# A change to a kernel

A Trainium2 kernel in Tile for eight cores. Each change is traced through the code before it is run; then its result is given, and at the end why.

## The inputs

From the reference program:

~~~python
D_MODEL = 1024
BATCH = 1
SEQ = 1024
DEPTH = 1
CHUNK = 64
HEAD_DIM = 64
D_MIX = D_MODEL
ROPE_THETA = 10000.0
NORM_EPS = 1e-6
SUBLN_EPS = 1e-5
NEG_INF = -1e30
SWA_WIDTH = D_MIX // 2
SWA_HEADS = SWA_WIDTH // HEAD_DIM
SWA_KV_HEADS = 2
SWA_GROUP = SWA_HEADS // SWA_KV_HEADS
SWA_WINDOW = 128
SWA_WINDOW_CHUNKS = SWA_WINDOW // CHUNK
DIFF_WIDTH = D_MIX - SWA_WIDTH
DIFF_HEADS = DIFF_WIDTH // (2 * HEAD_DIM)
Q_BLOCK = 128
Q_A = SWA_HEADS * HEAD_DIM
K_A = SWA_KV_HEADS * HEAD_DIM
V_A = SWA_KV_HEADS * HEAD_DIM
G_A = SWA_WIDTH
Q_B = DIFF_HEADS * 2 * HEAD_DIM
K_B = DIFF_HEADS * 2 * HEAD_DIM
V_B = DIFF_HEADS * 2 * HEAD_DIM
G_B = DIFF_WIDTH
IN_COLS = [Q_A, K_A, V_A, G_A, Q_B, K_B, V_B, G_B]
SPLITS = [int(v) for v in np.cumsum(IN_COLS)[:-1]]
D_IN = int(sum(IN_COLS))
kernel_name = "hymba_swa_sink_diffattn_gated_trunk"
_drawn_inputs = setup_float32
def setup_float32(seed: int = 0) -> dict:
    key = jax.random.key(0)
    ks = jax.random.split(key, 12)
    f32 = jnp.float32
    x = jax.random.normal(ks[0], (BATCH, SEQ, D_MODEL), f32)
    norm_w = 1.0 + 0.02 * jax.random.normal(ks[1], (DEPTH, D_MODEL), f32)
    w_in = jax.random.normal(ks[2], (DEPTH, D_MODEL, D_IN), f32) * D_MODEL ** -0.5
    sinks = 0.5 * jax.random.normal(ks[3], (DEPTH, SWA_HEADS), f32)
    lambda_q1 = 0.1 * jax.random.normal(ks[4], (DEPTH, HEAD_DIM), f32)
    lambda_k1 = 0.1 * jax.random.normal(ks[5], (DEPTH, HEAD_DIM), f32)
    lambda_q2 = 0.1 * jax.random.normal(ks[6], (DEPTH, HEAD_DIM), f32)
    lambda_k2 = 0.1 * jax.random.normal(ks[7], (DEPTH, HEAD_DIM), f32)
    subln_w = 1.0 + 0.02 * jax.random.normal(ks[8], (DEPTH, 2 * HEAD_DIM), f32)
    w_o = jax.random.normal(ks[9], (DEPTH, D_MIX, D_MODEL), f32) * D_MIX ** -0.5
    final_norm_w = 1.0 + 0.02 * jax.random.normal(ks[10], (D_MODEL,), f32)
    return {"x": x, "norm_w": norm_w, "w_in": w_in, "sinks": sinks,
            "lambda_q1": lambda_q1, "lambda_k1": lambda_k1,
            "lambda_q2": lambda_q2, "lambda_k2": lambda_k2,
            "subln_w": subln_w, "w_o": w_o, "final_norm_w": final_norm_w}
def setup_float32(seed=0):
    import zlib
    import numpy as np
    out = dict(_drawn_inputs(seed))
    spreads = {}
    factors = {'norm_w': 3.843,
     'sinks': 64.0,
     'lambda_k1': 5.688,
     'lambda_q2': 6.038,
     'subln_w': 25.096,
     'final_norm_w': 8.493}
    for name, (base, spread) in spreads.items():
        noise = np.random.default_rng([zlib.crc32(name.encode()), seed]).standard_normal(out[name].shape)
        drawn = base * np.exp(spread * noise) if base else spread * noise
        out[name] = __import__('jax').numpy.asarray(drawn.astype(out[name].dtype))
    for name, factor in factors.items():
        out[name] = (out[name] * factor).astype(out[name].dtype)
    return out
def setup_inputs():
    return {k: jnp.asarray(v).astype(jnp.bfloat16) for k, v in setup_float32(0).items()}
~~~

## The kernel

This version passes the check below.

~~~python
import numpy as np
import ml_dtypes
from concourse import mybir
import concourse.bass as bass
from concourse.libnrt import get_dma_mask_from_physical, logical_to_physical_core_id
F32 = mybir.dt.float32
BF = mybir.dt.bfloat16
AF = mybir.ActivationFunctionType
ALU = mybir.AluOpType
AX = mybir.AxisListType
POOL = mybir.EngineType.Pool
G8 = [list(range(8))]
D, S = 1024, 1024
QK, VB, QA, KVA, GG = 0, 512, 768, 1024, 1152
WC = 1664
def input_shard_spec():
    return {"x": (None, ("core_b", "hbm"), None)}
def _rope_table():
    pos = np.arange(S, dtype=np.float32)
    inv = (1.0 / (np.float32(10000.0) ** (np.arange(0, 64, 2, dtype=np.float32) / np.float32(64)))).astype(np.float32)
    f = pos[:, None] * inv[None, :]
    return np.concatenate([np.cos(f), np.sin(f)], axis=1).astype(np.float32)
def _consts():
    eye = np.eye(128, dtype=np.float32)
    mk = np.zeros((128, 128), np.float32)
    mk[:64, 64:] = -1e30
    return np.concatenate([eye, -eye, mk, mk.T], axis=1).astype(ml_dtypes.bfloat16)
def _halo_mask():
    m = np.zeros((8, 2, 128), np.float32)
    m[0, :, 64:] = -1e30
    m[4, :, 64:] = -1e30
    return m.reshape(8, 256).astype(ml_dtypes.bfloat16)
def kernel(tc, ins, outs):
    nc = tc.nc
    x, w, wo, out = ins["x"][0], ins["w_in"][0], ins["w_o"][0], outs[0][0]
    rope_d = nc.inline_tensor(_rope_table(), name="rope_tab")
    const_d = nc.inline_tensor(_consts(), name="const_tab")
    hmask_d = nc.inline_tensor(_halo_mask(), name="hmask_tab")
    with tc.sbuf_pool(name="sb", bufs=1) as sb, tc.sbuf_pool(name="wk", bufs=3) as wk, \
            tc.psum_pool(name="ps", bufs=1) as ps:
        def T(shape, dt, name):
            return sb.tile(shape, dt, name=name)
        BUFS = {"s": 2, "st": 2, "mm": 4}
        def bank(name, shape=None, dt=F32, tag="mm"):
            return ps.tile(shape or [128, 512], dt, name=name, tag=tag, bufs=BUFS[tag])
        qk_r = [T([128, 4, 192], BF, f"qk_r{f}") for f in range(2)]
        v_r = T([128, 4, 2, 130], BF, "v_r")
        kvc = [T([128, 130], BF, f"kvc{f}") for f in range(2)]
        pm = [T([128, 512], BF, f"pm{f}") for f in range(2)]
        ob = [T([128, 4, 128], BF, f"ob{f}") for f in range(2)]
        ev = [T([128, 2, 512], BF, f"ev{i}") for i in range(8)]
        shared = [t[:] for t in qk_r + [v_r, kvc[0]] + pm + ob + ev]
        with tc.collective(replica_groups=G8, shared_outs=shared, sems=16) as cc, tc.manual_schedule():
            sem = list(cc.sems)
            def arms():
                for arm in tc.SwitchCoreId(engines=[POOL], n=128):
                    me, base = arm.logical % 8, arm.logical - arm.logical % 8
                    ph = [logical_to_physical_core_id(base + r, arm.node_id_4) for r in range(8)]
                    def send(r, dst, src, s):
                        cc.remote_dma(dst, src, remote_sem=s, pid=ph[r] % 8, routing_id=arm.pa.rid,
                                      dma_engine_mask=get_dma_mask_from_physical(ph[me], ph[r]))
                    yield me, me % 4, me // 4, send
            ld = nc.sync.dma_start
            xo = [T([128, D], BF, f"xo{f}") for f in range(2)]
            for f in range(2):
                ld(out=xo[f][:], in_=x[f * 128:(f + 1) * 128, :])
            cst = T([128, 512], BF, "cst")
            nw8 = T([8, 128], BF, "nw8")
            nc.scalar.dma_start(out=nw8[:], in_=ins["norm_w"][0].rearrange("(k p) -> k p", p=128))
            nc.scalar.dma_start(out=cst[:], in_=const_d[:, :])
            ident, nident, mqk, mkq = (cst[:, j * 128:(j + 1) * 128] for j in range(4))
            pid = nc.sync.partition_id()
            ra = pid % 4
            cb = pid // 4
            wt = T([128, 8, WC], BF, "wt")
            def wload(dst, n, src, k0, k1):
                return ld(out=wt[:, k0:k1, dst:dst + n], in_=w[k0 * 128:k1 * 128, src].rearrange("(k p) c -> p k c", p=128))
            for k in range(0, 8, 4):
                wload(QK, 256, bass.ds(cb * 256 + 1280, 256), k, k + 4)
                wload(QK + 256, 256, bass.ds(cb * 256 + 1792, 256), k, k + 4)
                if k == 0:
                    rp = T([128, 2, 64], F32, "rp")
                    ld(out=rp[:], in_=rope_d[bass.ds(ra * 256, 256), :].rearrange("(f p) c -> p f c", f=2))
            wload(VB, 256, bass.ds(cb * 256 + 2304, 256), 0, 8)
            wload(QA, 256, bass.ds(cb * 256, 256), 0, 8)
            wload(KVA, 64, bass.ds(cb * 64 + 512, 64), 0, 8)
            wload(KVA + 64, 64, bass.ds(cb * 64 + 640, 64), 0, 8)
            hmask = T([1, 256], BF, "hmask")
            ld(out=hmask[:], in_=hmask_d[bass.ds(pid, 1), :])
            sinks = T([128, 4], BF, "sinks")
            ld(out=sinks[:], in_=ins["sinks"][0:1, bass.ds(cb * 4, 4)].partition_broadcast(128))
            wot = T([128, 8, 1024], BF, "wot")
            subw = T([128, 128], BF, "subw")
            lamt = T([128, 4, 64], BF, "lamt")
            xres = T([128, 2, 512], BF, "xres")
            fnw = T([128, 512], BF, "fnw")
            def late_loads(after):
                g = wload(GG, 256, bass.ds(cb * 256 + 768, 256), 0, 8)
                tc.add_manual_dep(g.ins, after.ins.name, mybir.DependencyInfo(mybir.DependencyClass.Sync, mybir.DependencyReason.DATA), reason="exchange first")
                wload(GG + 256, 256, bass.ds(cb * 256 + 2816, 256), 0, 8)
                ld(out=subw[:], in_=ins["subln_w"][0:1, :].partition_broadcast(128))
                for j, nm in enumerate(["lambda_q1", "lambda_q2", "lambda_k1", "lambda_k2"]):
                    ld(out=lamt[:, j, :], in_=ins[nm][0:1, :].partition_broadcast(128))
                ld(out=wot[:, 0:4, :], in_=wo[0:512, :].rearrange("(k p) c -> p k c", p=128))
                for h in range(2):
                    ld(out=xres[h * 64:(h + 1) * 64, :, :], in_=x.rearrange("(f q) c -> q f c", f=2)[bass.ds(cb * 64, 64), :, h * 512:(h + 1) * 512])
                ld(out=wot[:, 4:8, :], in_=wo[512:1024, :].rearrange("(k p) c -> p k c", p=128))
                for h in range(2):
                    ld(out=fnw[h * 64:(h + 1) * 64, :], in_=ins["final_norm_w"][:].unsqueeze(0)[:, h * 512:(h + 1) * 512].partition_broadcast(64))
            warm = T([128, 512], BF, "warm")
            nc.vector.memset(warm[:], 0.0)
            mhalf = T([128, 4], F32, "mhalf")
            nc.gpsimd.memset(mhalf[:], -0.5)
            ones = T([1, 64], BF, "ones")
            nc.gpsimd.memset(ones[:], 1.0)
            a2v = T([128, 2, 2, 130], BF, "a2v")
            nc.gpsimd.memset(a2v[:, :, :, 128:130], 1.0)
            a2q = [T([128, 4, 192], BF, f"a2q{f}") for f in range(2)]
            kvn = [T([128, 130], BF, f"kvn{f}") for f in range(2)]
            for f in range(2):
                nc.gpsimd.memset(a2q[f][:, :, 64:65], 0.0)
                nc.gpsimd.memset(kvn[f][:, 128:130], 1.0)
            for t in ev:
                nc.gpsimd.memset(t[:].rearrange("p b c -> p (b c)").bitcast(F32), 0.0)
            def rsq(a, n):
                nc.gpsimd.tensor_tensor(out=a, in0=a, in1=mhalf[:, 0:n], op=ALU.pow)
            def warmup(n):
                p = bank("warmp")
                for _ in range(n):
                    nc.tensor.matmul(p[:], lhsT=warm[:, 0:128], rhs=warm[:], start=True, stop=True)
            warmup(7)
            nwp = bank("nwp", [128, 8], BF)
            nc.tensor.transpose(nwp[:], nw8[:], ident[0:8, 0:8])
            nwT = T([128, 8], F32, "nwT")
            nc.vector.tensor_copy(out=nwT[:], in_=nwp[:])
            hT = [T([128, 8, 128], BF, f"hT{f}") for f in range(2)]
            r_o, r2, rt_o = [], [], []
            for f in range(2):
                ss = T([128, 1], F32, f"ss{f}")
                r = T([128, 1], F32, f"r{f}")
                junk = wk.tile([128, D], BF, name="junk")
                nc.scalar.activation(out=junk[:], in_=xo[f][:], func=AF.Square, accum_out=ss[:])
                nc.gpsimd.tensor_scalar(out=r[:], in0=ss[:], scalar1=1.0 / D, scalar2=1e-6, op0=ALU.mult, op1=ALU.add)
                rsq(r[:], 1)
                r_o.append(r)
                tp = bank(f"xT{f}", [128, 8, 128], BF, "s")
                for k in range(8):
                    nc.tensor.transpose(tp[:, k, :], xo[f][:, k * 128:(k + 1) * 128], ident)
                for c in range(2):
                    nc.vector.tensor_tensor(out=hT[f][:, 4 * c:4 * c + 4], in0=tp[:, 4 * c:4 * c + 4, :],
                                            in1=nwT[:, 4 * c:4 * c + 4].unsqueeze(2).to_broadcast([128, 4, 128]), op=ALU.mult)
            warmup(3)
            for f in range(2):
                t = T([128, 96], F32, f"rt{f}")
                nc.vector.tensor_scalar(out=t[:, 0:64], in0=rp[:, f, :], scalar1=r_o[f][:], scalar2=None, op0=ALU.mult)
                nc.vector.tensor_scalar(out=t[:, 64:96], in0=rp[:, f, 32:64], scalar1=r_o[f][:], scalar2=-1.0, op0=ALU.mult, op1=ALU.mult)
                rt_o.append(t)
            def rope(p, nh, t):
                pv = p.rearrange("p (h z d) -> p h z d", h=nh, z=2)
                A = wk.tile([128, 8, 2, 32], F32, name="ropeA")
                B = wk.tile([128, 8, 2, 32], F32, name="ropeB")
                nc.vector.tensor_tensor(out=A[:, 0:nh], in0=pv, in1=t[:, 0:32].unsqueeze(1).unsqueeze(1).to_broadcast([128, nh, 2, 32]), op=ALU.mult)
                for z in range(2):
                    s3 = (t[:, 64:96] if z == 0 else t[:, 32:64]).unsqueeze(1).to_broadcast([128, nh, 32])
                    nc.vector.tensor_tensor(out=B[:, 0:nh, z, :], in0=pv[:, :, 1 - z, :], in1=s3, op=ALU.mult)
                return A[:].rearrange("p h z d -> p h (z d)"), B[:].rearrange("p h z d -> p h (z d)")
            def proj(out_, f, c0, n, ks=range(8)):
                for k in ks:
                    nc.tensor.matmul(out_, lhsT=hT[f][:, k, :], rhs=wt[:, k, c0:c0 + n], start=(k == 0), stop=(k == 7))
            for f in range(2):
                t = T([128, 2], F32, f"r2_{f}")
                nc.gpsimd.tensor_scalar(out=t[:, 0:1], in0=r_o[f][:], scalar1=0.5, scalar2=None, op0=ALU.mult)
                nc.gpsimd.tensor_scalar(out=t[:, 1:2], in0=r_o[f][:], scalar1=0.4, scalar2=None, op0=ALU.mult)
                r2.append(t)
            m2 = T([128, 128], F32, "m2")
            for c in range(2):
                nc.gpsimd.tensor_tensor(out=m2[:, c * 64:(c + 1) * 64], in0=ident[:, 0:64], in1=ident[:, 64:128], op=ALU.add)
            pqk = [bank(f"pqk{f}", tag="st") for f in range(2)]
            for ks in (range(0, 4), range(4, 8)):
                for f in range(2):
                    proj(pqk[f][:], f, QK, 512, ks)
            pv_ = [bank(f"pv{f}", [128, 256]) for f in range(2)]
            for f in range(2):
                proj(pv_[f][:], f, VB, 256)
            qf = [T([128, 4, 64], F32, f"qf{f}") for f in range(2)]
            for f in range(2):
                A, B = rope(pqk[f][:], 8, rt_o[f])
                qh, ql, kh = (a2q[f][:, :, c:c + 64] for c in (0, 64, 128))
                nc.vector.tensor_tensor(out=qf[f][:], in0=A[:, 0:4], in1=B[:, 0:4], op=ALU.add)
                nc.gpsimd.tensor_tensor(out=kh, in0=A[:, 4:8], in1=B[:, 4:8], op=ALU.add)
                nc.scalar.copy(out=qh, in_=qf[f][:])
                last = (nc.gpsimd if f == 0 else nc.vector).tensor_tensor(out=ql[:, :, 1:64], in0=qf[f][:, :, 1:64], in1=qh[:, :, 1:64], op=ALU.subtract)
                for me, a, b, send in arms():
                    for j in range(4):
                        send(4 * b + j, qk_r[f][:, a, :], a2q[f][:, j, :], sem[f])
                cc.wait_inc(sem[f], 64, acquire=[qk_r[f][:]])
                if f == 0:
                    for g in range(2):
                        nc.scalar.activation(out=a2v[:, :, g, 0:128], in_=pv_[g][:].rearrange("p (h d) -> p h d", h=2), func=AF.Copy, scale=r_o[g][:])
            for me, a, b, send in arms():
                for j in range(4):
                    send(4 * b + j, v_r[:, a, :, :], a2v[:, j // 2, :, :], sem[2])
            cc.wait_inc(sem[2], 64, acquire=[v_r[:]])
            late_loads(last)
            sk32 = T([128, 4], F32, "sk32")
            sk8 = T([128, 4], F32, "sk8")
            nc.gpsimd.tensor_copy(out=sk32[:], in_=sinks[:])
            nc.gpsimd.tensor_scalar(out=sk8[:], in0=sinks[:], scalar1=8.0, scalar2=None, op0=ALU.mult)
            qa = [T([128, 4, 64], BF, f"qa{f}") for f in range(2)]
            def swa_proj(f):
                pq = bank(f"pqa{f}", [128, 384])
                proj(pq[:], f, QA, 384)
                A, B = rope(pq[:, 0:320], 5, rt_o[f])
                nc.gpsimd.tensor_tensor(out=kvn[f][:, 0:64], in0=A[:, 4], in1=B[:, 4], op=ALU.add)
                nc.scalar.activation(out=kvn[f][:, 64:128], in_=pq[:, 320:384], func=AF.Copy, scale=r_o[f][:])
                if f == 1:
                    for me, a, b, send in arms():
                        send(4 * b + (a + 1) % 4, kvc[0][64:128, :], kvn[1][64:128, :], sem[3])
                    cc.wait_inc(sem[3], 16, acquire=[kvc[0][64:128, :]])
                else:
                    nc.gpsimd.tensor_copy(out=kvc[1][64:128, :], in_=kvn[0][64:128, :])
                nc.gpsimd.tensor_copy(out=kvc[f][0:64, :], in_=kvn[f][0:64, :])
                nc.gpsimd.tensor_tensor(out=qa[f][:], in0=A[:, 0:4], in1=B[:, 0:4], op=ALU.add)
            qkaT = [T([128, 4, 128], BF, f"qkaT{f}") for f in range(2)]
            def swa_tr(f):
                tq = bank(f"tqa{f}", [128, 4, 128], BF)
                for j in range(2):
                    nc.tensor.transpose(tq[:, j, :], qa[f][:, 2 * j:2 * j + 2, :].rearrange("p z d -> p (z d)"), ident)
                for j, t in enumerate((kvc[f], kvn[f])):
                    for z in range(2):
                        nc.tensor.transpose(tq[z * 64:(z + 1) * 64, 2 + j, :], t[:, 0:64], ident)
                nc.scalar.copy(out=qkaT[f][:], in_=tq[:])
            sw = {}
            def swa_scores(f):
                qkT = qkaT[f]
                m4 = T([128, 4], F32, f"m4{f}")
                nb = T([128, 4], F32, f"nb{f}")
                es = T([128, 4], F32, f"es{f}")
                pa = T([128, 4, 128], BF, f"pa{f}")
                sz = [bank(f"sa{f}{z}", [128, 2, 128]) for z in range(2)]
                if f == 0:
                    for z in range(2):
                        nc.tensor.matmul(sz[z][0:64].rearrange("p a b -> p (a b)"), lhsT=ones[:], rhs=hmask[:], start=True, stop=False)
                for c in range(2):
                    for j in range(2):
                        for z in range(2):
                            pr = slice(z * 64, z * 64 + 64)
                            masked = f == 0 and c == 0
                            nc.tensor.matmul(sz[z][c * 64:(c + 1) * 64, j, :], lhsT=qkT[pr, j, c * 64:(c + 1) * 64],
                                             rhs=qkT[pr, 2 + c, :], start=not masked, stop=(not masked or j == 1))
                for z in range(2):
                    nc.vector.reduce_max(out=m4[:].rearrange("p (j z) -> p z j", z=2)[:, z], in_=sz[z][:], axis=AX.X)
                nc.vector.tensor_tensor(out=m4[:], in0=m4[:], in1=sk8[:], op=ALU.max)
                nc.vector.tensor_scalar(out=nb[:], in0=m4[:], scalar1=-0.125, scalar2=None, op0=ALU.mult)
                nc.gpsimd.tensor_tensor(out=es[:], in0=sk32[:], in1=nb[:], op=ALU.add)
                for h in range(4):
                    nc.scalar.activation(out=pa[:, h, :], in_=sz[h % 2][:, h // 2, :], func=AF.Exp, scale=0.125, bias=nb[:, h:h + 1])
                nc.scalar.activation(out=es[:], in_=es[:], func=AF.Exp)
                sw[f] = (pa, es)
            us = [T([128, 512], F32, f"u{f}") for f in range(2)]
            pmo = [T([128, 512], BF, f"pmo{f}") for f in range(2)]
            def gates(f):
                pg = bank(f"pg{f}")
                proj(pg[:], f, GG, 512)
                th = wk.tile([128, 512], F32, name="th")
                nc.scalar.activation(out=th[:], in_=pg[:], func=AF.Tanh, scale=r2[f][:, 0:1])
                nc.vector.scalar_tensor_tensor(out=us[f][:], in0=th[:], scalar=1.0, in1=pg[:], op0=ALU.add, op1=ALU.mult)
                ub = us[f][:, 256:512]
                nc.gpsimd.tensor_scalar(out=ub, in0=ub, scalar1=r2[f][:, 1:2], scalar2=None, op0=ALU.mult)
                nc.gpsimd.tensor_tensor(out=pmo[f][:, 256:512].rearrange("p (h d) -> p h d", h=2), in0=ub.rearrange("p (h d) -> p h d", h=2),
                                        in1=subw[:].unsqueeze(1).to_broadcast([128, 2, 128]), op=ALU.mult)
            oas = {}
            def swa_out1(f):
                pa, es = sw[f]
                tp = bank(f"tpa{f}", [128, 4, 128], BF)
                for h in range(4):
                    nc.tensor.transpose(tp[:, h, :], pa[:, h, :], ident)
                paT = T([128, 4, 128], BF, f"paT{f}")
                nc.scalar.copy(out=paT[:], in_=tp[:])
                oas[f] = paT
            def swa_out2(f):
                pa, es = sw[f]
                paT = oas[f]
                oa = bank(f"oa{f}", [128, 4, 65])
                for h in range(4):
                    for c in range(2):
                        nc.tensor.matmul(oa[c * 64:(c + 1) * 64, h, :], lhsT=paT[:, h, c * 64:(c + 1) * 64],
                                         rhs=(kvc, kvn)[c][f][:, 64:129], start=True, stop=True)
                rs = wk.tile([128, 4], F32, name="rs")
                nc.vector.tensor_tensor(out=rs[:], in0=oa[:, :, 64], in1=es[:], op=ALU.add)
                nc.vector.reciprocal(out=rs[:], in_=rs[:])
                nc.vector.tensor_scalar(out=rs[:], in0=rs[:], scalar1=r2[f][:, 0:1], scalar2=None, op0=ALU.mult)
                uv = us[f][:, 0:256].rearrange("p (h d) -> p h d", h=4)
                nc.gpsimd.tensor_tensor(out=uv, in0=uv, in1=rs[:].unsqueeze(2).to_broadcast([128, 4, 64]), op=ALU.mult)
                nc.vector.tensor_tensor(out=pmo[f][:, 0:256].rearrange("p (h d) -> p h d", h=4), in0=oa[:, :, 0:64], in1=uv, op=ALU.mult)
                for me, a, b, send in arms():
                    for bb in range(2):
                        send(a + 4 * bb, pm[f][b * 64:(b + 1) * 64, :], pmo[f][bb * 64:(bb + 1) * 64, :], sem[4 + f])
                cc.wait_inc(sem[4 + f], 24, acquire=[pm[f][:]])
            nlam = T([128, 1], F32, "nlam")
            def lam():
                lp = T([128, 2, 64], F32, "lp")
                nc.gpsimd.tensor_tensor(out=lp[:], in0=lamt[:, 0:2, :], in1=lamt[:, 2:4, :], op=ALU.mult)
                ls = T([128, 2], F32, "ls")
                nc.vector.reduce_sum(out=ls[:], in_=lp[:], axis=AX.X)
                nc.scalar.activation(out=ls[:], in_=ls[:], func=AF.Exp)
                nc.gpsimd.tensor_tensor(out=nlam[:], in0=ls[:, 1:2], in1=ls[:, 0:1], op=ALU.subtract)
                nc.gpsimd.tensor_scalar(out=nlam[:], in0=nlam[:], scalar1=-0.2, scalar2=None, op0=ALU.add)
            qT = [T([128, 4, 128], BF, f"qT{f}") for f in range(2)]
            kT = T([128, 4, 2, 128], BF, "kT")
            def qkt(f):
                tq = bank(f"tq{f}", [128, 4, 128], BF)
                tk = bank(f"tk{f}", [128, 4, 128], BF)
                for i in range(4):
                    nc.tensor.transpose(tq[:, i, :], qk_r[f][:, i, 0:128], ident)
                for i in range(4):
                    for z in range(2):
                        nc.tensor.transpose(tk[z * 64:(z + 1) * 64, i, :], qk_r[f][:, i, 128:192], ident)
                nc.vector.tensor_copy(out=qT[f][:], in_=tq[:])
                nc.scalar.copy(out=kT[:, :, f, :], in_=tk[:])
                nc.vector.memset(kT[64:65, :, f, :], 1.0)
            kTf = kT[:].rearrange("p a f b -> p (a f b)")
            st_ = {}
            def stA(i):
                mx2 = wk.tile([128, 2], F32, name="mx2")
                n = (i + 1) * 128
                for c in range(0, n, 512):
                    e = min(n, c + 512)
                    s_ = bank("sc", tag="s")
                    nc.tensor.matmul(s_[:, 0:e - c], lhsT=qT[i % 2][:, i // 2, :], rhs=kTf[:, c:e], start=True, stop=(e != n))
                    if e == n:
                        nc.tensor.matmul(s_[:, n - 128 - c:n - c], lhsT=mkq, rhs=ident, start=False, stop=True)
                    nc.vector.reduce_max(out=mx2[:, c // 512:c // 512 + 1], in_=s_[:, 0:e - c], axis=AX.X)
                mx = wk.tile([128, 1], BF, name="mx")
                if n > 512:
                    nc.vector.tensor_tensor(out=mx[:], in0=mx2[:, 0:1], in1=mx2[:, 1:2], op=ALU.max)
                else:
                    nc.vector.tensor_copy(out=mx[:], in_=mx2[:, 0:1])
                st_[i] = mx
            def stM(i):
                mx = st_[i]
                mrow = bank("mrow", [128, 128])
                nc.tensor.matmul(mrow[:], lhsT=mx[:].to_broadcast([128, 128]), rhs=nident, start=True, stop=True)
                nc.vector.tensor_copy(out=qT[i % 2][64:65, i // 2, :], in_=mrow[64:65, :])
            def stB(i):
                pt = wk.tile([128, 8, 128], BF, name="pt")
                for c in range(0, i + 1, 4):
                    m = min(4, i + 1 - c)
                    st = bank("st", tag="st")
                    for j in range(c, c + m):
                        o = st[:, (j - c) * 128:(j - c + 1) * 128]
                        nc.tensor.matmul(o, lhsT=kT[:, j // 2, j % 2, :], rhs=qT[i % 2][:, i // 2, :], start=True, stop=(j != i))
                        if j == i:
                            nc.tensor.matmul(o, lhsT=mqk, rhs=ident, start=False, stop=True)
                    nc.scalar.activation(out=pt[:, c:c + m, :].rearrange("p a b -> p (a b)"), in_=st[:, 0:m * 128], func=AF.Exp, scale=0.125)
                st_[i] = pt
            def stC(i):
                pt = st_[i]
                ov = bank("ov", [128, 130])
                for j in range(i + 1):
                    nc.tensor.matmul(ov[:, 0:129], lhsT=pt[:, j, :], rhs=v_r[:, j // 2, j % 2, 0:129], start=(j == 0), stop=(j == i))
                rc = wk.tile([128, 1], F32, name="rc")
                oo = T([128, 128], BF, f"oo{i}")
                nc.vector.reciprocal(out=rc[:], in_=ov[:, 128:129])
                nc.vector.tensor_scalar(out=oo[:], in0=ov[:, 0:128], scalar1=rc[:], scalar2=None, op0=ALU.mult)
                f = i % 2
                for me, a, b, send in arms():
                    for bb in range(2):
                        send(i // 2 + 4 * bb, ob[f][b * 64:(b + 1) * 64, a, :], oo[bb * 64:(bb + 1) * 64, :], sem[6 + f])
            def o_recv(f):
                cc.wait_inc(sem[6 + f], 4 * 16 + 4 * 8, acquire=[ob[f][:]])
            y_, mT_ = {}, {}
            def ymm(f, js, last):
                y, mT = y_[f], mT_[f]
                for j in js:
                    for b in range(2):
                        for h in range(2):
                            nc.tensor.matmul(y[h * 64:(h + 1) * 64, :], lhsT=mT[:, j, b * 64:(b + 1) * 64],
                                             rhs=wot[:, (j // 2) * 4 + b * 2 + j % 2, h * 512:(h + 1) * 512],
                                             start=False, stop=(last and j == js[-1] and b == 1))
            def fin1a(f):
                tm = bank(f"tma{f}", [128, 2, 128], BF)
                mT = mT_[f] = T([128, 4, 128], BF, f"mT{f}")
                for j in range(2):
                    nc.tensor.transpose(tm[:, j, :], pm[f][:, j * 128:(j + 1) * 128], ident)
                nc.scalar.copy(out=mT[:, 0:2, :], in_=tm[:])
            def fin1b(f):
                y = y_[f] = bank(f"y{f}")
                nc.tensor.matmul(y[:], lhsT=ident, rhs=xres[:, f, :], start=True, stop=False)
                ymm(f, [0, 1], False)
            dd = {}
            def fin2a(f):
                obv = ob[f][:].rearrange("p (h t) d -> p h t d", t=2)
                df = T([128, 2, 128], F32, f"df{f}")
                s2 = T([128, 2], F32, f"s2{f}")
                nc.vector.scalar_tensor_tensor(out=df[:], in0=obv[:, :, 1, :], scalar=nlam[:], in1=obv[:, :, 0, :], op0=ALU.mult, op1=ALU.add)
                for h in range(2):
                    junk = wk.tile([128, 128], BF, name="junk4")
                    nc.scalar.activation(out=junk[:], in_=df[:, h, :], func=AF.Square, accum_out=s2[:, h:h + 1])
                nc.gpsimd.tensor_scalar(out=s2[:], in0=s2[:], scalar1=1.0 / 128, scalar2=1e-5, op0=ALU.mult, op1=ALU.add)
                rsq(s2[:], 2)
                dd[f] = df, s2
            def fin2b(f):
                df, s2 = dd[f]
                mb = T([128, 2, 128], BF, f"mb{f}")
                for h in range(2):
                    nc.vector.scalar_tensor_tensor(out=mb[:, h, :], in0=df[:, h, :], scalar=s2[:, h:h + 1],
                                                   in1=pm[f][:, 256 + h * 128:384 + h * 128], op0=ALU.mult, op1=ALU.mult)
                tm = bank(f"tmb{f}", [128, 2, 128], BF)
                for j in range(2):
                    nc.tensor.transpose(tm[:, j, :], mb[:, j, :], ident)
                nc.scalar.copy(out=mT_[f][:, 2:4, :], in_=tm[:])
            def fin2c(f):
                ymm(f, [2, 3], True)
                fs = T([128, 1], F32, f"fs{f}")
                junk = wk.tile([128, 512], BF, name="junk5")
                nc.scalar.activation(out=junk[:], in_=y_[f][:], func=AF.Square, accum_out=fs[:])
                dd[f] = fs
            def fin2d(f):
                fp = bank(f"fp{f}", [128, 1])
                nc.tensor.matmul(fp[:], lhsT=m2[:], rhs=dd[f][:], start=True, stop=True)
                fr = T([128, 1], F32, f"fr{f}")
                nc.vector.tensor_scalar(out=fr[:], in0=fp[:], scalar1=1.0 / D, scalar2=1e-6, op0=ALU.mult, op1=ALU.add)
                rsq(fr[:], 1)
                dd[f] = fr
            def fin2e(f):
                yo = T([128, 512], BF, f"yo{f}")
                nc.vector.scalar_tensor_tensor(out=yo[:], in0=y_[f][:], scalar=dd[f][:], in1=fnw[:], op0=ALU.mult, op1=ALU.mult)
                order = [0, 2, 4, 6] if f == 0 else [7, 5, 3, 1]
                for me, a, b, send in arms():
                    for aa in range(4):
                        if a == aa:
                            send(0, ev[2 * a + f][:, b, :], yo[:], sem[8 + 2 * a + f])
                    if me == 0:
                        for i in order:
                            cc.wait_inc(sem[8 + i], 24, acquire=[ev[i][:]])
                for i in order:
                    for h in range(2):
                        ld(out=out[i * 128:(i + 1) * 128, h * 512:(h + 1) * 512].rearrange("(b p) c -> p b c", b=2), in_=ev[i][h * 64:(h + 1) * 64])
            swa_proj(1)
            swa_proj(0)
            qkt(0)
            qkt(1)
            steps = {
                0: [lambda: swa_tr(0), lambda: swa_tr(1)],
                1: [lambda: swa_scores(0), lam],
                2: [lambda: gates(0), lambda: swa_out1(0)],
                3: [lambda: swa_out2(0), lambda: swa_scores(1)],
                4: [lambda: gates(1), lambda: swa_out1(1)],
                5: [lambda: swa_out2(1), lambda: fin1a(0)],
                6: [lambda: fin1b(0), lambda: fin2a(0)],
                7: [lambda: fin2b(0), lambda: fin2c(0)],
                8: [lambda: fin2d(0), lambda: fin1a(1)],
                9: [lambda: fin2e(0), lambda: fin1b(1)],
            }
            seq = [0, 2, 4, 6, 7, 5, 3, 1]
            for n in range(10):
                if n < 8:
                    stA(seq[n])
                if n >= 2:
                    stC(seq[n - 2])
                if 0 <= n - 1 < 8:
                    stM(seq[n - 1])
                for g in steps[n][:1]:
                    g()
                if 0 <= n - 1 < 8:
                    stB(seq[n - 1])
                for g in steps[n][1:]:
                    g()
                if n == 5:
                    o_recv(0)
            o_recv(1)
            fin2a(1)
            fin2b(1)
            fin2c(1)
            fin2d(1)
            fin2e(1)
~~~

## The check

Each version is built for the chip and then run in the instruction-level simulator with its race detector on. The run must end, and the outputs must be finite and agree with the reference within bounds. A version can fail by a data race, a semaphore race, a deadlock, NaN or inf, wrong values, a read of memory that it has not written, or a refusal by the build. The simulator fills memory that was never written with NaN and refuses most reads of bytes that still belong to an earlier tile. Tile gives a tile its slot at its first write; tiles of one tag take their slots in the order in which the code first writes them, while other ready work may be reordered; a deadlock over slots is found when the kernel is built.

## Change 1, to the kernel above

~~~diff
--- before.py
+++ after.py
@@ -50,15 +50,18 @@
         ob = [T([128, 4, 128], BF, f"ob{f}") for f in range(2)]
         ev = [T([128, 2, 512], BF, f"ev{i}") for i in range(8)]
         shared = [t[:] for t in qk_r + [v_r, kvc[0]] + pm + ob + ev]
-        with tc.collective(replica_groups=G8, shared_outs=shared, sems=16) as cc, tc.manual_schedule():
+        with tc.collective(replica_groups=G8, shared_outs=shared, sems=17) as cc, tc.manual_schedule():
             sem = list(cc.sems)
+            sent = [0] * 8
             def arms():
                 for arm in tc.SwitchCoreId(engines=[POOL], n=128):
                     me, base = arm.logical % 8, arm.logical - arm.logical % 8
                     ph = [logical_to_physical_core_id(base + r, arm.node_id_4) for r in range(8)]
                     def send(r, dst, src, s):
-                        cc.remote_dma(dst, src, remote_sem=s, pid=ph[r] % 8, routing_id=arm.pa.rid,
-                                      dma_engine_mask=get_dma_mask_from_physical(ph[me], ph[r]))
+                        mask = get_dma_mask_from_physical(ph[me], ph[r])
+                        cc.remote_dma(dst, src, remote_sem=s, local_sem=sem[16], pid=ph[r] % 8, routing_id=arm.pa.rid,
+                                      dma_engine_mask=mask)
+                        sent[me] += bin(mask).count("1")
                     yield me, me % 4, me // 4, send
             ld = nc.sync.dma_start
             xo = [T([128, D], BF, f"xo{f}") for f in range(2)]
@@ -423,14 +426,17 @@
                 nc.vector.tensor_scalar(out=fr[:], in0=fp[:], scalar1=1.0 / D, scalar2=1e-6, op0=ALU.mult, op1=ALU.add)
                 rsq(fr[:], 1)
                 dd[f] = fr
+            yos = [T([128, 512], BF, f"yo{f}") for f in range(2)]
             def fin2e(f):
-                yo = T([128, 512], BF, f"yo{f}")
+                yo = yos[f]
                 nc.vector.scalar_tensor_tensor(out=yo[:], in0=y_[f][:], scalar=dd[f][:], in1=fnw[:], op0=ALU.mult, op1=ALU.mult)
                 order = [0, 2, 4, 6] if f == 0 else [7, 5, 3, 1]
                 for me, a, b, send in arms():
                     for aa in range(4):
                         if a == aa:
                             send(0, ev[2 * a + f][:, b, :], yo[:], sem[8 + 2 * a + f])
+                    if f == 1:
+                        cc.wait_inc(sem[16], sent[me], acquire_for_writing=[t[:] for t in a2q + [a2v, kvn[1]] + pmo + yos], block_collective=True)
                     if me == 0:
                         for i in order:
                             cc.wait_inc(sem[8 + i], 24, acquire=[ev[i][:]])
~~~

### Trace

1. The diff by hunk.
 - Hunk 1: `sems=16` becomes `sems=17`. `sent = [0] * 8` is a Python list that lives while the kernel is built. Each `cc.remote_dma` gains `local_sem=sem[16]`, and each send adds the mask's bit count to `sent[me]`.
 - Hunk 2a: the `yo{f}` tiles move from inside `fin2e` to the list `yos`; shape, dtype and names are unchanged.
 - Hunk 2b: on `f == 1`, every arm gains `cc.wait_inc(sem[16], sent[me], acquire_for_writing=[...], block_collective=True)`, placed after its sends and before core 0's waits on `sem[8 + i]`.

2. Semaphore indices. Do old uses collide with `sem[16]`? Existing uses are `sem[f]` (0, 1), `sem[2]`, `sem[3]`, `sem[4 + f]` (4, 5), `sem[6 + f]` (6, 7), and `sem[8 + 2 * a + f]` with a up to 3 and f up to 1 (8 to 15). Index 16 is fresh and exists with 17 semaphores. The Trainium skill's overview gives 256 hardware semaphores per NeuronCore, of which some are reserved, so one more is no pressure. No collision.

3. The `yos` move. Who writes `yos[f]` before the send reads it? `yo = yos[f]` is followed by `nc.vector.scalar_tensor_tensor(out=yo[:], ...)`, then `send(0, ..., yo[:], ...)`. For f=0 the tile `yos[1]` has not yet been written, but the acquire names it only under `if f == 1`, after its write. The two tiles had distinct names in an sb pool with bufs=1 before as well, so space is the same. That part holds.

4. What one send adds to a semaphore. The receive counts of the passing code give the mask sizes. `pm[f]` is waited at 24 with two senders, one on each b side. `sem[0]` is waited at 64 for four senders of one side, so 16 each. Hence same-side masks have 16 bits and cross-side masks 8, and 16 + 8 = 24. `4 * 16 + 4 * 8` on `sem[6 + f]` agrees. If the local semaphore steps once per participating engine, as the remote one does, `bin(mask).count("1")` is the right unit. The local increment's exact rule is not in the printed lines; the remote rule is the only evidence.

5. The true total of one core, one send list at a time.
 - qk: 2 f × 4 sends × 16 = 128.
 - v: 4 × 16 = 64.
 - kvc: 1 × 16 = 16.
 - pm: 2 f × (16 + 8) = 48.
 - ob: 8 values of i × (16 + 8) = 192.
 - ev: for each f exactly one `aa` equals a, so 2 sends to core 0, of 16 bits when b = 0 and 8 when b = 1: 32 or 16.

 The sums are 480 for cores 0 to 3 and 464 for cores 4 to 7. That is all `sem[16]` on one core can ever receive, since it is used only as `local_sem` of that core's own sends.

6. What does `sent[me]` hold when the wait is written? The list is updated by Python, in the body of `send`, each time an arm is traced. The loop is `for arm in tc.SwitchCoreId(engines=[POOL], n=128)`, and the key is `me, base = arm.logical % 8, arm.logical - arm.logical % 8`. A remainder and a base are taken from the logical number, and `base + r` selects the eight cores of that arm's chip. So the arms run over logical numbers up to 127: sixteen groups of eight.

7. Run the first `arms()` loop by hand, f=0 for qk. Arm logical 0: me=0, four sends, `sent[0]` = 64. Logical 1: `sent[1]` = 64. Logical 8: me=0 again, base=8, four more sends, `sent[0]` = 128. A middle trip, logical 64: me=0 for the ninth time, `sent[0]` = 576. Logical 120 is the sixteenth, `sent[0]` = 1024. One core executes only one of those sixteen arms and its semaphore gains 64. After a single switch the Python count is already sixteen times the machine count.

8. Does any line reset the count or key it by arm? The only lines that touch it are `sent = [0] * 8`, `sent[me] += ...` and the wait. The key is `me`, never `arm.logical`, and there is no reset between arms. Nothing undoes the factor.

9. The last trip, `fin2e(1)`. Before its switch, `sent[0]` = 16 × (128 + 64 + 16 + 48 + 192 + 16) = 16 × 464 = 7424. Arm logical 0 sends once more (+16) and then writes `wait_inc(sem[16], 7440, ...)`. Arm logical 8 writes 7456, and the values climb to 7680 at logical 120. For me=4, the first arm has 16 × (448 + 8) + 8 = 7304. Core 0 in the simulator takes its own arm and waits for at least 7440 on a semaphore that stops at 480. Core 4 waits for at least 7304 and reaches 464.

10. Would the wait matter if the semaphore stalls? It precedes `if me == 0: for i in order: cc.wait_inc(sem[8 + i], 24, ...)`. Core 0's Pool queue therefore never reaches the acquires of `ev[7], ev[5], ev[3], ev[1]`, and the `ld(out=out[...], in_=ev[i]...)` stores that depend on them cannot go. The other cores hang on Pool too, so the run does not end.

11. Could the count be once per core after all? Only if the switch yields eight arms for `n=128`; its body is not printed. In that case the wait would be 480 or 464, every counted send would already be issued ahead of it on the same Pool stream, and no send awaits a later step of another core. No cycle would arise, and a wait for the full total cannot be met by a subset of increments.

12. The acquire list. `a2q`, `a2v`, `kvn[1]`, `pmo` and `yos` are sources of sends; the `oo{i}` tiles are left out. Nothing writes any of them after the wait, so the omission opens no overwrite. What `block_collective=True` adds is not visible here.

13. Weighing. The indices, the moved tile and the acquire list close on printed lines. The count does not: a build-time list keyed by `arm.logical % 8` sums sixteen arms while a core runs one, so the wait asks for about 7,300 to 7,700 against 464 or 480. With 128 arms that stall is met on every schedule. The forecast is a hang at the last Pool wait; the doubt is how many arms the switch yields.

Verdict before the run: it deadlocks (chance of passing: 24 in 100).

### Result

The version deadlocked.

~~~text
concourse.bass_interp.DeadlockException: Deadlock detected!
 Core 0 deadlocked waiting for Sem97 (barrier_Pool_Activation_PE_DVE_SP_release), sem=0 is_ge 1 in instruction I-9394
 Core 0 deadlocked waiting for Sem97 (barrier_Pool_Activation_PE_DVE_SP_release), sem=0 is_ge 1 in instruction I-9396
~~~

## Trying a fix

Steps 7 to 9 found it: `sent[me]` sums sixteen arms, so core 0 waits for at least 7440 on `sem[16]`, which gains 480. `Sem97` at 0 in `I-9394` and `I-9396` is the engines' release barrier, likely stranded behind that Pool wait, which the printed lines do not name.

~~~diff
--- before.py
+++ after.py
@@ -53,7 +53,7 @@
         with tc.collective(replica_groups=G8, shared_outs=shared, sems=17) as cc, tc.manual_schedule():
             sem = list(cc.sems)
-            sent = [0] * 8
+            sent = {}
             def arms():
-                for arm in tc.SwitchCoreId(engines=[POOL], n=128):
+                for n, arm in enumerate(tc.SwitchCoreId(engines=[POOL], n=128)):
                     me, base = arm.logical % 8, arm.logical - arm.logical % 8
                     ph = [logical_to_physical_core_id(base + r, arm.node_id_4) for r in range(8)]
@@ -62,5 +62,6 @@
                         cc.remote_dma(dst, src, remote_sem=s, local_sem=sem[16], pid=ph[r] % 8, routing_id=arm.pa.rid,
                                       dma_engine_mask=mask)
-                        sent[me] += bin(mask).count("1")
+                        sent[n] = sent.get(n, 0) + bin(mask).count("1")
+                    send.n = n
                     yield me, me % 4, me // 4, send
             ld = nc.sync.dma_start
@@ -437,5 +438,5 @@
                             send(0, ev[2 * a + f][:, b, :], yo[:], sem[8 + 2 * a + f])
                     if f == 1:
-                        cc.wait_inc(sem[16], sent[me], acquire_for_writing=[t[:] for t in a2q + [a2v, kvn[1]] + pmo + yos], block_collective=True)
+                        cc.wait_inc(sem[16], sent[send.n], acquire_for_writing=[t[:] for t in a2q + [a2v, kvn[1]] + pmo + yos], block_collective=True)
                     if me == 0:
                         for i in order:
~~~

Each arm now adds only its own sends over all switches, so cores 0 to 3 wait for 480 and cores 4 to 7 for 464, all issued earlier by the same core. The key assumes that every switch yields its arms in one order. Two doubts remain: that the local semaphore gains one per mask bit, and that the join pads 464 up to 480 cleanly. Both seem likelier than not. Chance of passing: 72 in 100.

The patched version passed the check.

The pass confirms that a total per arm can be reached, so the patch cures the fault and keeps the blocking wait, the local semaphore and the acquire list whole; it was not run on a chip. Its key is the position in the switch, which rests on a guess that every switch yields its arms in one order; `arm.logical`, read in `arms()`, would need no such order. The pass does not show how many arms share a `me`.

## Why change 1 failed

The deciding rule: a blocking wait inside an arm asks for that arm's announced count, which, on a semaphore used only as `local_sem` of that core's own sends, must not exceed what the executed arm can deliver. Without the block the same limit holds, since every announced count is waited for at the end of the kernel. It follows from two facts: Python traces every arm, and a core runs one. Before the change no total was summed over arms: every `wait_inc` took a count fixed by the code, such as 64 or 24, and none blocked the collective.

On a chip (not run) an unreachable Pool wait would hang too; the Trainium skill's page on debugging hangs lists unsatisfiable semaphore waits as a cause.

The trace in hindsight. Steps 6 to 9 decided it: the list keyed by `me`, run through sixteen arms.

Step 6 took sixteen groups of arms from `n=128`, and steps 11 and 13 left their number open; the deadlock and the pass of the patched version together settle that several arms share a `me`, though not that there are sixteen, so the totals near 7,300 to 7,700 in steps 9 and 13, and the 7440 in the try, stay unconfirmed. Step 4 guessed that the local semaphore gains one per mask bit; the pass shows that it gains at least the announced count. Step 10 is wrong to place the `ev` acquires in Pool's queue: these `wait_inc`s, without `block_collective=True`, declare a count and execute nothing, and the blocking wait ahead of them is what holds Pool. The step also rested on a guess about which stores are held, and its claim that the other cores hang is not in the message, which prints Core 0 only.

To carry over. Where a Python counter is raised inside `SwitchCoreId` arms and later used as the count of a `wait_inc` on a semaphore used only as `local_sem`, blocking or not, run it over all the arms and compare it with what the one executed arm can send; a key that tells the arms apart keeps the two equal, which the logical number modulo eight does not.
